# A change to a kernel

A Trainium2 kernel in raw Bass. Each change is traced through the code before it is run; then its result is given, and at the end why.

## The inputs

From the reference program:

~~~python
D_MODEL = 1024
BATCH = 1
SEQ = 1024
DEPTH = 1
DEC_BATCH = 8
DEC_SEQ = 1
PAST_LEN = 8192
PAGE_SIZE = 128
D_MIX = D_MODEL
C_A = D_MIX // 2
C_B = D_MIX - C_A
HEAD_A = 64
H_A = C_A // HEAD_A
LORA_DECAY = 32
LORA_AAA = 32
LORA_GATE = 96
N_SHIFT = 3 * C_A + LORA_DECAY + LORA_AAA + LORA_GATE
N_IN = N_SHIFT + 2 * C_B
SPLIT_A = (C_A, 2 * C_A, 3 * C_A, 3 * C_A + LORA_DECAY, 3 * C_A + LORA_DECAY + LORA_AAA)
CONV_W = 4
LRU_BLOCKS = 8
LRU_BW = C_B // LRU_BLOCKS
LRU_C = 8.0
N_GROUPS = 4
EXP_PER_GROUP = 4
N_EXPERTS = N_GROUPS * EXP_PER_GROUP
TOP_K = 2
D_EXPERT = 256
ALPHA = (2 * DEPTH) ** 0.25
BETA = (8 * DEPTH) ** -0.25
LN_EPS = 1e-5
GN_EPS = 64e-5
kernel_name = "hymba_rwkv7_rglru_hmoe_deepnorm_step"
~~~

The reference program's inputs, by name, type and shape:

~~~text
x_prompt: float32 [1, 1024, 1024]
x_sample: float32 [8, 1, 1024]
c_prompt: float32 [1, 1024]
c_sample: float32 [8, 1024]
state_wkv: float32 [1, 8, 8, 64, 64]
state_shift: float32 [1, 8, 1024]
state_conv: float32 [1, 8, 3, 512]
state_lru: float32 [1, 8, 512]
w_ada: float32 [1, 1024, 6144]
b_ada: float32 [1, 6144]
w_in: float32 [1, 1024, 2720]
mu_shift: float32 [1, 1696]
w0: float32 [1, 512]
w_decay_up: float32 [1, 32, 512]
a0: float32 [1, 512]
w_a_up: float32 [1, 32, 512]
w_g_up: float32 [1, 96, 512]
k_k: float32 [1, 512]
k_a: float32 [1, 512]
r_k: float32 [1, 8, 64]
lnx_gain: float32 [1, 512]
lnx_bias: float32 [1, 512]
conv_w: float32 [1, 4, 512]
conv_b: float32 [1, 512]
w_rgate: float32 [1, 8, 64, 64]
b_rgate: float32 [1, 512]
w_igate: float32 [1, 8, 64, 64]
b_igate: float32 [1, 512]
lru_lambda: float32 [1, 512]
w_out: float32 [1, 1024, 1024]
ln1_gain: float32 [1, 1024]
ln1_bias: float32 [1, 1024]
w_router_group: float32 [1, 1024, 4]
b_router_group: float32 [1, 4]
w_router_expert: float32 [1, 1024, 16]
b_router_expert: float32 [1, 16]
w_exp_gate: float32 [1, 16, 1024, 256]
w_exp_up: float32 [1, 16, 1024, 256]
w_exp_down: float32 [1, 16, 256, 1024]
ln2_gain: float32 [1, 1024]
ln2_bias: float32 [1, 1024]
~~~

## The kernel

This version passes the check below. Parts that the changes do not touch are left out, as marked.

~~~python
from contextlib import ExitStack
import numpy as np
import concourse.bass as bass
from concourse import mybir
ALU = mybir.AluOpType
ACT = mybir.ActivationFunctionType
F32 = mybir.dt.float32
I32 = mybir.dt.int32
U32 = mybir.dt.uint32
AX_X = mybir.AxisListType.X
P = 128
D_MODEL = 1024
KC = D_MODEL // P
SEQ = 1024
DEC = 8
NTOK = SEQ + DEC
NCOL = NTOK + DEC
NJ = 4
HEAD = 64
CHUNK = 64
HALF = 512
GRP = 256
PAD = 3
# ... lines 24 to 30 left out
MOD0 = 8
# ... lines 32 to 44 left out
def build(nc, x_all, c_t, shift_t, wkv0, conv0, lru0, state_conv, w_ada, b_ada, w_in, w_lo, prm, mu_lo,
# ... lines 46 to 52 left out
    with ExitStack() as ctx:
        def sb(name, shape, stack=ctx):
# ... lines 55 to 57 left out
        ps = ctx.enter_context(nc.psum_tensor("ps", [P, 8, 512], F32))
        arena = ctx.enter_context(nc.sbuf_tensor("arena", [P, ARENA], F32))
        at = [0]
        def take(n):
            at[0] += n
            assert at[0] <= ARENA
            return arena[:, at[0] - n:at[0]]
# ... lines 65 to 68 left out
        yT = v3(take(KC * NTOK), KC)
        modT = v3(take(48 * 9), 48)
        ident = take(P)
        blk_ones = take(P)
# ... lines 73 to 78 left out
        before = take(P)
# ... lines 80 to 90 left out
        S = v3(take(2 * P), 2)
# ... lines 92 to 97 left out
        psm = take(3 * NJ * DEC).rearrange("p (q j b) -> p q j b", q=3, j=NJ)
        pgs = v3(take(NJ * DEC), NJ)
        pxs = v3(take(NJ * DEC), NJ)
        base = at[0]
# ... lines 102 to 112 left out
        mod_mm = sem("mod_mm")
        mod_out = sem("mod_out")
# ... lines 115 to 123 left out
        win_out = sem("win_out")
        lora_shifted = sem("lora_shifted")
        lora_tanh = sem("lora_tanh")
        lora_ready = sem("lora_ready")
        outs = sem("outs")
# ... lines 129 to 136 stand in the diff
                   "dt_out", "ak_out", "de_out", "tok_out", "akv_out", "d2_out", "d4_out", "d8_out",
                   "p1_out", "p2_out", "p3_out", "nt_out", "f_out", "z0_out", "f2_out", "z1_out",
# ... lines 139 to 142 left out
        SAMP = {}
# ... lines 144 to 188 left out
        y_ready = sem("y_ready")
        y_stored = [sem(f"y_stored{i}") for i in range(2)]
# ... lines 191 to 197 stand in the diff
        wa_up = take(512)[0:64]
        g_up = take(512)[0:96]
# ... lines 200 to 212 stand in the diff
                o = g * GB
                self.c0 = g * GRP
                self.b = 4 * g
                def take(n):
                    nonlocal o
                    o += n
                    return grpb[:, o - n:o]
# ... lines 220 to 240 left out
                return ps[:, self.b + i, :]
        grp = [Grp(0), Grp(1)]
        ada = [grpb[:, 2048 * i:2048 * (i + 1)].rearrange("p (k m) -> p k m", k=KC) for i in range(2)]
        xn = ([work[:, D_MODEL * i:D_MODEL * (i + 1)] for i in range(5)] +
              [grpb[:, GB + D_MODEL * i:GB + D_MODEL * (i + 1)] for i in range(4)])
        cs = work[:, 5 * D_MODEL:5 * D_MODEL + 72].rearrange("p (k b) -> p k b", k=KC)
        csg = work[:, 5 * D_MODEL + 72:5 * D_MODEL + 144].rearrange("p (k b) -> p k b", k=KC)
        at[0] = base
        x1 = v3(take(9 * D_MODEL), 9)
        rowb = v3(take(4 * D_MODEL), 4)
        lgt = v3(take(9 * 20), 9)
        rt_a = [v3(take(9 * 4), 9) for _ in range(8)]
        rt_s = [take(9) for _ in range(8)]
        pos1, pos2, pp1, pp2, psn = (take(9) for _ in range(5))
# ... lines 255 to 284 left out
        s_vr, s_sa, s_yr = (take(32) for _ in range(3))
        s_yrow = take(P)[0:32]
# ... lines 287 to 293 stand in the diff
        uu = v3(take(4 * P), 4)
        tcmp = v3(take(STEPS * NEXP), STEPS)
        at[0] = late
        exgu = [v3(arena[:, yT_at + 4096 * b:yT_at + 4096 * (b + 1)], KC) for b in range(2)]
        exdn = [v3(arena[:, 2048 * b:2048 * (b + 1)], 2) for b in range(2)]
        xg = v3(take(2 * D_MODEL), 2)
        xgt = [v3(take(D_MODEL), KC) for _ in range(2)]
# ... lines 301 to 307 left out
        V, A, T, G = nc.vector, nc.scalar, nc.tensor, nc.gpsimd
        HV = {**h, **g_, **samp}
        ROWS2 = (16, 32, 24, 40)
        def pcol(q, j):
            return par[:, q, j:j + 1]
        D_W0, D_A0, D_OKA, D_RG, D_IG, D_ML, D_NML, D_TMP = range(8)
        def dcol(q, j):
            return der[:, q, j:j + 1]
        @block.sync
        def _(sp):
            sp.dma_start(cs, c_t).then_inc(ld_cs, 16)
            for dst, src in ((par, prm), (mu_wa, mu_lo[0:64]), (mu_gd, mu_lo[64:160]), (bada, b_ada),
                             (wa_up, w_wa_up), (g_up, w_g_up)):
                sp.dma_start(dst, src).then_inc(ld_const, 16)
# ... lines 322 to 325 left out
            def load_mod(n):
                if n >= 2:
                    sp.wait_ge(mod_mm, n - 1)
# ... lines 329 to 337 left out
            sp.dma_start(hT[:, :, NTOK:NCOL], shift_t).then_inc(ld_prev, 16)
            for n in range(3):
                sp.dma_start(win[:, n % 3, :], w_in[n]).then_inc(ld_win[n % 3], 16)
# ... lines 341 to 343 left out
            for n in range(3, 5 * NJ):
                sp.wait_ge(win_mm, 3 * (n - 3 + 2) + 3)
                sp.dma_start(win[:, n % 3, :], w_in[n]).then_inc(ld_win[n % 3], 16)
            sp.wait_ge(win_mm, 3 * (5 * NJ + 2))
            sp.wait_ge(outs, 16 * 5)
            for k in range(KC):
                sp.dma_start(wout[:, k, :], w_out[k]).then_inc(ld_wout, 16)
            sp.wait_ge(HV["half_done"], 2 * NJ)
# ... lines 352 to 368 left out
            for i, (r0, rt) in enumerate(TILES):
# ... lines 370 to 372 left out
                if i == 6:
                    sp.wait_ge(outs, 16 * 8)
                    sp.wait_ge(ld_late, 16 * 10)
                    sp.dma_start(rows_s[0:DEC], mod_scr[:, 1:9, :].rearrange("n b c -> b n c")).then_inc(ld_late, 16)
# ... lines 377 to 395 left out
        def _(pool):
            def link(ins):
                chain_p.on(ins)
                pool.wait_ge(chain_p.sem, chain_p.n)
# ... lines 400 to 411 left out
            for n in range(2):
                for dst, src in ((rg, w_rg), (ig, w_ig)):
                    r0 = slice(64 * n, 64 * n + 64)
                    pool.dma_start(dst[r0, :, r0], src[:, r0, :].rearrange("j c d -> c j d")).then_inc(ld_samp, 16)
# ... lines 416 to 440 left out
            link(G.iota(iota_t, [[P, STEPS + 1]], base=0, channel_multiplier=0, allow_small_or_imprecise_dtypes=True))
            link(G.iota(tok_id, [[P, 9]], base=0, channel_multiplier=1, allow_small_or_imprecise_dtypes=True))
            select(valid[:, 8:9], [[1, 1]], ALU.is_ge, DEC - 1, -1)
            select(tok_id[:, 8:9], [[1, 1]], ALU.is_ge, DEC - 1, -1)
            G.tensor_scalar(blk_mean, blk_ones, 1.0 / HEAD, None, ALU.mult).then_inc(consts_ready, 1)
            pool.wait_ge(ht_dve, 9)
            pool.wait_ge(ht_act, 8)
# ... lines 448 to 454 stand in the diff
            pool.dma_start(s_Sf, wkv0).then_inc(ld_samp, 16)
            pool.dma_start(s_conv, conv0).then_inc(ld_samp, 16)
            pool.dma_start(s_lru0, lru0).then_inc(ld_samp, 16)
            pool.dma_start(wkvp_o.rearrange("j p v -> p j v"), sfin).then_inc(outs, 16)
# ... lines 459 to 478 left out
            pool.wait_ge(outs, 16 * 7)
            pool.wait_ge(*SAMP["s_y"])
            pool.dma_start(wkvs_o, s_Sf).then_inc(outs, 16)
# ... lines 482 to 487 left out
            pool.wait_ge(outs, 16 * 8)
            pool.dma_start(lru_o, lru_last).then_inc(outs, 16)
# ... lines 490 to 508 left out
            pool.wait_ge(outs, 16 * 9)
        @block.tensor
        def _(pe):
            bank = [ps[:, i, :] for i in range(8)]
            pe.wait_ge(silu_ready, 1)
            def mod_mms(n, bank_):
                pe.wait_ge(ld_ada[n % 2], 16 * (n // 2 + 1))
                for m in range(2):
                    for k in range(KC):
                        mm = T.matmul(ps[:, bank_, 16 * m:16 * m + 9], ada[n % 2][:, k, P * m:P * m + P],
                                      csg[:, k, :], start=(k == 0), stop=(k == KC - 1))
                mm.then_inc(mod_mm, 1)
# ... lines 521 to 523 left out
            pe.wait_ge(mod_out, MOD0)
# ... lines 525 to 531 left out
                                      xn[i][0:rt, P * k:P * k + P], ident[0:rt, 0:rt])
                tr_.then_inc(xn_turned, 1)
# ... lines 534 to 540 stand in the diff
                    for k in range(KC):
                        mm = T.matmul(ps[0:rows, c, 0:w], lhs(k), hT[:, k, c0:c0 + w],
                                      start=(k == 0), stop=(k == KC - 1))
# ... lines 544 to 552 stand in the diff
            pe.wait_ge(ld_const, 16 * 6)
            pe.wait_ge(ld_samp, 16 * 4)
# ... lines 555 to 585 stand in the diff
                                yield hh, a, slice(HEAD * hh, HEAD * hh + HEAD)
                    def stage(g, name, waits, products):
                        gi = 2 * it + g
                        for w in waits:
                            pe.wait_ge(HV[w], gi + 1)
                        for out, lhs, rhs in products:
                            mm = T.matmul(out, lhs, rhs, start=True, stop=True)
# ... lines 593 to 611 left out
                    for g in range(2):
                        q = grp[g]
                        pe.wait_ge(HV["ak_out"], 2 * it + g + 1)
# ... lines 615 to 667 left out
                    for g in range(2):
# ... lines 669 to 677 left out
                        for n in range(4):
# ... lines 679 to 690 left out
                            t_ = slice(P * a + HEAD * c, P * a + HEAD * c + HEAD)
                            T.matmul(q.bank(1)[:, t_], S[:, n % 2, :], q.rh[:, t_], start=False,
# ... lines 693 to 698 stand in the diff
            pe.wait_ge(HV["half_done"], 2 * NJ)
            for n in range(4):
                mm = T.transpose(bank[0][0:9 * KC, P * n:P * n + P],
                                 modT[:, ROWS2[n]:ROWS2[n] + KC, :].rearrange("p k b -> p (k b)"), ident)
            mm.then_inc(row_mm, 1)
            for b_, lhs, rhs in ((4, wa_up[0:32], pwa[0:32]), (5, wa_up[32:64], pwa[32:64]), (6, g_up, pgd)):
# ... lines 705 to 833 left out
        def _(act):
            def link(ins):
                chain_a.on(ins)
                act.wait_ge(chain_a.sem, chain_a.n)
            act.wait_ge(ld_cs, 16)
            A.activation(csg, cs, ACT.Tanh, scale=0.5).then_inc(cond_tanh, 1)
# ... lines 840 to 843 left out
            A.activation(der[:, D_TMP, :], der[:, D_TMP, :], ACT.Ln, bias=ones[:, 0:1]).then_inc(lam_ln, 1)
            for i, (r0, rt) in enumerate(TILES):
# ... lines 846 to 848 left out
                A.activation(sd[0:rt], mv[0:rt, 1:2], ACT.Sqrt, bias=eps[0:rt, 0:1]).then_inc(sd_ready, 1)
            act.wait_ge(mod_out, MOD0)
            for i, (r0, rt) in enumerate(TILES):
                if i < 8:
                    act.wait_ge(xn_turned, i + 1)
                    for k in range(4, 8):
# ... lines 855 to 871 stand in the diff
            A.activation(pwa[0:32, PAD:PAD + NTOK], pwa[0:32, PAD:PAD + NTOK], ACT.Tanh).then_inc(lora_tanh, 1)
            A.activation(pgd[:, PAD:PAD + NTOK], pgd[:, PAD:PAD + NTOK], ACT.Tanh, scale=0.5).then_inc(lora_tanh, 1)
            act.wait_ge(params_ready, 1)
# ... lines 875 to 910 stand in the diff
                    def two(g, b):
                        return ps[:, 4 * g + b:4 * g + b + 2, :].rearrange("p b x -> p (b x)")
                    for g in range(2):
                        q = grp[g]
                        act.wait_ge(HV["turned"], 2 * it + g + 1)
                        A.activation(q.vb, q.bank(3), ACT.Copy)
                        A.activation(q.kflat, q.bank(2)[:, 256:512], ACT.Copy)
                        A.activation(q.z_flat[:, 0:256], q.bank(2)[:, 0:256], ACT.Copy).then_inc(HV["tok_out"], 1)
# ... lines 919 to 931 left out
                    for g in range(2):
                        q = grp[g]
                        act.wait_ge(state_mm, 4 * (2 * it + g + 1))
                        A.activation(Y[:, q.c0:q.c0 + GRP], q.bank(1)[:, 0:GRP], ACT.Copy).then_inc(HV["y_out"], 1)
                    act.wait_ge(HV["centred"], it + 1)
                    A.activation(tmp, Y, ACT.Square).then_inc(HV["ysq_ready"], 1)
                    act.wait_ge(HV["var_mm"], it + 1)
                    A.activation(eP, ps[:, 1, :], ACT.Sqrt, bias=eps[:, 1:2]).then_inc(HV["gsd_ready"], 1)
            def tile_act(dst, src, f, scale, bias):
                for j in range(NJ):
                    s_ = dcol(scale, j) if isinstance(scale, int) else scale
                    last = A.activation(dst[:, j, :], src(j), f, scale=s_, bias=dcol(bias, j))
# ... lines 944 to 949 left out
            A.activation(s_g, ps[:, 6, 0:SN].rearrange("p (j b) -> p j b", j=NJ), ACT.Copy).then_inc(SAMP["s_wa"][0], 1)
# ... lines 951 to 954 left out
            tile_act(s_tr, lambda j: s_tr[:, j, :], ACT.Exp, D_NML, D_NML).then_inc(SAMP["s_lexp"][0], 1)
            act.wait_ge(*SAMP["s_lam"])
            A.activation(s_vecs[:, 1], s_lam, ACT.Exp).then_inc(SAMP["s_w"][0], 1)
            act.wait_ge(*SAMP["s_norm"])
            A.activation(s_t.rearrange("p j b -> p (j b)"), ps[:, 4, 0:SN], ACT.Sqrt).then_inc(SAMP["s_nrm"][0], 1)
            act.wait_ge(*SAMP["s_q"])
            A.activation(s_t2, s_t2, ACT.Sqrt).then_inc(SAMP["s_mult"][0], 1)
            A.activation(s_mu, pgs, ACT.Gelu_apprx_tanh).then_inc(SAMP["s_gelu"][0], 1)
            def h2t_copy(i):
# ... lines 964 to 967 left out
                for n in range(2):
                    last = A.activation(h2t[:, 4 * n:4 * n + 4, 0:rt],
                                        ps[:, 4 + n, :].rearrange("p (k t) -> p k t", k=4)[:, :, 0:rt], ACT.Copy)
                last.then_inc(h2t_out, 1)
            for i, (r0, rt) in enumerate(TILES):
                if i == 6:
                    act.wait_ge(*SAMP["s_cent"])
                    A.activation(s_t, s_y, ACT.Square).then_inc(SAMP["s_sqr"][0], 1)
                if i == 8:
                    h2t_copy(7)
                    act.wait_ge(*SAMP["s_var"])
                    A.activation(s_t1.rearrange("p j b -> p (j b)"), ps[:, 7, 0:SN], ACT.Sqrt,
                                 bias=eps[:, 1:2]).then_inc(SAMP["s_gsd"][0], 1)
                act.wait_ge(var_ready, 9 + 2 * i + 1)
                A.activation(sd[0:rt], mv[0:rt, 1:2], ACT.Sqrt, bias=eps[0:rt, 0:1]).then_inc(sd_ready, 1)
                act.wait_ge(var_ready, 9 + 2 * i + 2)
                A.activation(sd[0:rt], mv[0:rt, 1:2], ACT.Sqrt, bias=eps[0:rt, 0:1]).then_inc(sd_ready, 1)
# ... lines 985 to 988 left out
            A.activation(rt_a[0], rt_a[0], ACT.Exp).then_inc(ex_ready, 1)
            act.wait_ge(lg2_ready, 1)
            A.activation(rt_s[3], rt_s[3], ACT.Exp).then_inc(ex2_ready, 1)
            act.wait_ge(route_ready, 1)
            def rows_copy(s, b):
                act.wait_ge(xg_turned, s + 1)
                A.activation(xgt[b].rearrange("p k t -> p (k t)"), ps[:, 0:2, :].rearrange("p b x -> p (b x)"),
                             ACT.Copy).then_inc(xgt_out, 1)
# ... lines 997 to 999 left out
            def hidden_copy(s, b):
                act.wait_ge(hid_turned, s + 1)
                A.activation(hidt[b].rearrange("p c t -> p (c t)"), ps[:, 4 + b, 0:DEXP], ACT.Copy).then_inc(hidt_out, 1)
# ... lines 1003 to 1023 left out
            for i, (r0, rt) in enumerate(TILES):
                act.wait_ge(var_ready, 27 + i + 1)
                A.activation(sd[0:rt], mv[0:rt, 1:2], ACT.Sqrt, bias=eps[0:rt, 0:1]).then_inc(sd_ready, 1)
# ... lines 1027 to 1031 left out
        def _(dve):
            def link(ins):
                chain_v.on(ins)
                dve.wait_ge(chain_v.sem, chain_v.n)
            def done(ins, s_, n):
                ins.then_inc(s_, 1)
                dve.wait_ge(s_, n)
            TT, TS, STT = V.tensor_tensor, V.tensor_scalar, V.scalar_tensor_tensor
# ... lines 1040 to 1058 left out
            def mod_rows(n):
                dve.wait_ge(mod_mm, n + 1)
                src = ps[:, n, 0:32].rearrange("p (m b) -> p m b", m=2)[:, :, 0:9]
                TT(modT[:, 2 * n:2 * n + 2, :], src, bada[:, 2 * n:2 * n + 2].unsqueeze(2).to_broadcast([P, 2, 9]),
                   ALU.add).then_inc(mod_out, 1)
            def ht_tile(i):
                r0, rt = TILES[i]
                dve.wait_ge(xn_turned, i + 1)
                if i < 8:
                    for k in range(4):
                        last = TS(hT[:, k, r0:r0 + rt], ps[:, 2 * (i % 4), P * k:P * k + P],
                                  modT[:, 8 + k, 0:1], modT[:, k, 0:1], ALU.mult, ALU.add)
                else:
                    for b_ in range(2):
                        src = ps[:, 2 * (i % 4) + b_, :].rearrange("p (k t) -> p k t", k=4)[:, :, 0:DEC]
                        dst = hT[:, 4 * b_:4 * b_ + 4, SEQ:NTOK]
                        link(TT(dst, src, modT[:, 8 + 4 * b_:12 + 4 * b_, 1:9], ALU.mult))
                        last = TT(dst, dst, modT[:, 4 * b_:4 * b_ + 4, 1:9], ALU.add)
                last.then_inc(ht_dve, 1)
# ... lines 1078 to 1086 left out
            dve.wait_ge(mod_out, MOD0)
# ... lines 1088 to 1093 left out
            S0, S1 = PAD + SEQ, PAD + NTOK
            dve.wait_ge(win_out, 6)
            for b_, mu, rows in ((pwa, mu_wa, 64), (pgd, mu_gd, 96)):
                link(shift(b_, PAD + HALF, HALF, mu, rows))
                link(shift(b_, PAD, HALF, mu, rows))
                link(TT(tmp[0:rows, 0:DEC], b_[:, S1:S1 + DEC], b_[:, S0:S1], ALU.subtract))
                link(STT(out=b_[:, S0:S1], in0=tmp[0:rows, 0:DEC], scalar=mu, in1=b_[:, S0:S1], op0=ALU.mult,
                         op1=ALU.add))
            V.memset(rs, 0.0).then_inc(lora_shifted, 1)
# ... lines 1103 to 1167 stand in the diff
                        return m.unsqueeze(1).to_broadcast([P, 4, P])
                    def v4(ap):
                        return ap.rearrange("p h a t -> p (h a) t")
                    for g in range(2):
                        q = grp[g]
                        gi = 2 * it + g + 1
# ... lines 1174 to 1210 left out
                    for g in range(2):
# ... lines 1212 to 1217 left out
                        for n in range(4):
                            t_ = q.tt[:, n % 2, n // 2, :]
                            end = q.c0 + CHUNK * n + CHUNK - 1
                            last = STT(out=t_, in0=ident, scalar=eP[:, end:end + 1], in1=t_, op0=ALU.mult, op1=ALU.add)
                        done(last, HV["tt_out"], gi)
                    for g in range(2):
                        q = grp[g]
                        for n in range(4):
                            cur = 4 * (2 * it + g) + n + 1
                            dve.wait_ge(state_mm, cur)
                            done(TT(S[:, (n + 1) % 2, :], q.bank(2 + n % 2)[:, 256:384], blk_ones, ALU.mult),
                                 state_out, cur)
                    dve.wait_ge(HV["mean_mm"], n1)
                    done(TT(Y, Y, ps[:, 0, :], ALU.subtract), HV["centred"], n1)
                    dve.wait_ge(HV["gsd_ready"], n1)
                    link(V.reciprocal(eP, eP))
# ... lines 1234 to 1243 stand in the diff
            V.tensor_copy(mod_rows_sb, ps[0:9 * KC, 0, :]).then_inc(row_out, 1)
            dve.wait_ge(ld_samp, 16 * 7)
            link(TT(s_xc, s_conv[:, :, 0, :], pb(CW0), ALU.mult))
            for m in (1, 2, 3):
                link(TT(s_kk, s_conv[:, :, m, :] if m < 3 else pxs, pb(CW0 + m), ALU.mult))
                link(TT(s_xc, s_xc, s_kk, ALU.add))
            done(TT(s_xc, s_xc, pb(C_BIAS), ALU.add), *SAMP["s_conv"])
# ... lines 1251 to 1316 left out
            dve.wait_ge(outs, 16 * 7)
# ... lines 1318 to 1422 left out
            for n in range(18):
# ... lines 1424 to 1426 left out
                TS(uu[:, n % 4, :], iota_p, pp[:, n % 9:n % 9 + 1], None, ALU.is_equal).then_inc(hot_ready, 1)
# ... lines 1428 to 1466 left out
def kernel(x_prompt, x_sample, c_prompt, c_sample, state_wkv, state_shift, state_conv, state_lru,
# ... lines 1468 to 1475 left out
    def rows(w):
# ... lines 1477 to 1483 left out
    at = {"k": ca, "r": 0, "v": 2 * ca, "rec": sh + ca, "gate": sh}
    mu = np.asarray(mu_shift)[0]
    st = np.asarray(state_wkv)[0].reshape(DEC, NJ, 2, HEAD, HEAD)
    d = {
        "x_all": x,
        "c_t": c.reshape(9, KC, P).transpose(2, 1, 0),
        "shift_t": np.asarray(state_shift)[0].reshape(DEC, KC, P).transpose(2, 1, 0),
        "wkv0": st.transpose(1, 0, 2, 3, 4).reshape(P, 2048),
        "conv0": np.asarray(state_conv)[0].reshape(DEC, 3, NJ, P).transpose(3, 2, 1, 0),
        "lru0": np.asarray(state_lru)[0].reshape(DEC, NJ, P).transpose(2, 1, 0),
        "state_conv": np.asarray(state_conv)[0],
# ... lines 1495 to 1501 stand in the diff
            lnx_gain[0], lnx_bias[0], conv_w[0][0], conv_w[0][1], conv_w[0][2], conv_w[0][3], conv_b[0],
            b_rgate[0], b_igate[0], lru_lambda[0])], 1),
        "mu_lo": mu[3 * ca:].reshape(160, 1),
# ... lines 1505 to 1516 left out
    outs = {"y_all": (NTOK, D_MODEL), "wkvp_o": (NJ, P, P), "wkvs_o": (P, 2048), "shift_o": (P, KC, 9),
# ... lines 1518 to 1524 left out
    for name, shape in outs.items():
# ... lines 1526 to 1540 left out
~~~

## The check

Each version is built for the chip and then run in the instruction-level simulator with its race detector on. The run must end, and the outputs must be finite and agree with the reference within bounds. A version can fail by a data race, a semaphore race, a deadlock, NaN or inf, wrong values, a read of memory that it has not written, or a refusal by the build. The simulator fills memory that was never written with NaN and refuses most reads of bytes that still belong to an earlier tile.

## Change 1, to the kernel above

~~~diff
--- before.py
+++ after.py
@@ -129,8 +129,8 @@
         def names(*ns):
             return {n: sem(n) for n in ns}
         h = names("up_mm", "gate_mm", "norm_mm", "bonus_mm", "mean_mm", "var_mm",
-                  "ta_ready", "g_ready", "sq_ready", "nrm_ready", "exp_ready", "gates_tanh",
-                  "lru_exp", "lru_mult", "gelu_ready", "conv_ready", "cum_ready", "q_ready",
+                  "ta_ready", "sq_ready", "nrm_ready", "exp_ready", "gates_tanh",
+                  "lru_exp", "lru_mult", "conv_ready", "cum_ready", "q_ready",
                   "rkp_ready", "prep_done", "shifted", "bonus_out", "centred", "ysq_ready", "gsd_ready", "half_done")
         g_ = names("gram_b", "gram_k", "gram_l", "turned", "akv_mm", "d2_mm", "p2_mm", "p3_mm", "p4_mm",
                    "f_mm", "z1_mm", "z2_mm", "rt_mm",
@@ -191,7 +191,7 @@
         chain_v = Signal(ctx, nc, "chain_v")
         chain_a = Signal(ctx, nc, "chain_a")
         chain_p = Signal(ctx, nc, "chain_p")
-        pk, pr, pv, prec, pgate = (take(PAD + NCOL) for _ in range(5))
+        pk, pr, pv, prec = (take(PAD + NCOL) for _ in range(4))
         pwa = take(PAD + NCOL)[0:64]
         pgd = take(PAD + NCOL)[0:96]
         win = v3(take(3 * KC * P), 3)
@@ -200,13 +200,18 @@
         rg = v3(take(NJ * P), NJ)
         ig = v3(take(NJ * P), NJ)
         reset = take(HALF)
-        work = take(16 * HALF)
-        (tmp, lam, cum, eP, eN, aa, kk, k2, bb, AR0, AR1, Bh, Kh, rkp, gg, Y) = (
-            work[:, i * HALF:(i + 1) * HALF] for i in range(16))
-        AR = work[:, 9 * HALF:11 * HALF].rearrange("p (w t) -> p w t", w=2)
+        work = take(18 * HALF)
+        tmp, Y = work[:, 0:HALF], work[:, HALF:2 * HALF]
+        kept, ARs = [], []
+        for n in range(2):
+            o = (2 + 8 * n) * HALF
+            kept.append([work[:, o + i * HALF:o + (i + 1) * HALF] for i in range(8)])
+            ARs.append(work[:, o:o + 2 * HALF].rearrange("p (w t) -> p w t", w=2))
         GB = 5888
         grpb = take(2 * GB)
-        xc, tr, ti, t2, hs = (grpb[:, i * HALF:(i + 1) * HALF] for i in range(5))
+        gbuf = [grpb[:, i * HALF:(i + 1) * HALF] for i in range(22)]
+        lru_bufs = [gbuf[5 * n:5 * n + 5] for n in range(2)]
+        prep_bufs = [gbuf[10 + 6 * n:16 + 6 * n] for n in range(2)]
         wlo = grpb[:, 4096:4096 + KC * 160].rearrange("p (k m) -> p k m", k=KC)
         class Grp:
             def __init__(self, g):
@@ -287,7 +292,6 @@
         s_conv = take(3 * SN).rearrange("p (j r b) -> p j r b", j=NJ, r=3)
         s_lru0 = take(SN).rearrange("p (j b) -> p j b", j=NJ)
         mod_rows_sb = take(4 * P)[0:9 * KC]
-        assert at[0] <= base + 32845
         at[0] = late
         ge = take(9 * (STEPS + 1)).rearrange("p (i s) -> p i s", i=9)
         wt = take(2 * 9 * STEPS).rearrange("p (a i s) -> p a i s", a=2, i=9)
@@ -448,7 +452,7 @@
             pool.dma_start(shift_o, hT[:, :, SEQ - 1:NTOK]).then_inc(outs, 16)
             pool.dma_start(convs_o, state_conv[:, 1:3, :]).then_inc(outs, 16)
             for j in range(NJ):
-                pool.wait_ge(win_out, 6 + 15 * j + 12)
+                pool.wait_ge(win_out, 6 + 15 * j + 9)
                 pool.dma_start(conv_o[j], prec[:, PAD + SEQ - 3:PAD + NTOK]).then_inc(outs, 16)
             pool.wait_ge(HV["half_done"], 2 * NJ)
             pool.wait_ge(HV["y_out"], 16)
@@ -534,7 +538,7 @@
             pe.wait_ge(ht_dve, 9)
             pe.wait_ge(ht_act, 8)
             pe.wait_ge(ld_prev, 16)
-            def project(n, lhs, rows):
+            def project(n, lhs, rows, beside=None):
                 for c, (c0, w) in enumerate(COLS):
                     if n:
                         pe.wait_ge(win_out, 3 * (n - 1) + c + 1)
@@ -544,9 +548,10 @@
                     mm.then_inc(win_mm, 1)
                     m = MOD0 + 3 * n + c
                     if m < 24:
-                        if m >= MOD0 + 2:
-                            pe.wait_ge(mod_out, m - 1)
-                        mod_mms(m, 3 + m % 2)
+                        pe.wait_ge(mod_out, m)
+                        mod_mms(m, 7)
+                    if beside:
+                        beside(c)
             pe.wait_ge(ld_lo, 16)
             project(0, lambda k: wlo[:, k, 0:64], 64)
             project(1, lambda k: wlo[:, k, 64:160], 96)
@@ -555,31 +560,52 @@
             for j in range(NJ):
                 if j:
                     pe.wait_ge(HV["half_done"], 2 * j)
-                for q in range(5):
+                js = slice(P * j, P * j + P)
+                def project_tile(q, beside=None):
                     n = 5 * j + q
                     pe.wait_ge(ld_win[n % 3], 16 * (n // 3 + 1))
-                    project(n + 2, lambda k: win[:, n % 3, P * k:P * k + P], P)
+                    project(n + 2, lambda k: win[:, n % 3, P * k:P * k + P], P, beside)
+                def norms(c):
+                    if c == 1:
+                        for hf in range(2):
+                            pe.wait_ge(HV["ta_ready"], 2 * j + hf + 1)
+                            pe.wait_ge(HV["sq_ready"], 2 * j + hf + 1)
+                            T.matmul(bank[3 + 2 * hf], blk_ones, prep_bufs[hf][0], start=True,
+                                     stop=True).then_inc(HV["norm_mm"], 1)
+                def bonuses(c):
+                    if c == 1:
+                        for hf in range(2):
+                            pe.wait_ge(HV["gates_tanh"], 2 * j + hf + 1)
+                            pe.wait_ge(HV["rkp_ready"], 2 * j + hf + 1)
+                            T.matmul(bank[3 + 2 * hf], blk_ones, kept[hf][7], start=True,
+                                     stop=True).then_inc(HV["bonus_mm"], 1)
+                project_tile(0)
+                if j == 0:
+                    pe.wait_ge(lora_ready, 1)
+                for hf in range(2):
+                    t0 = PAD + hf * HALF
+                    T.matmul(bank[3 + 2 * hf], wa_up[0:32, js], pwa[0:32, t0:t0 + HALF], start=True, stop=True)
+                    T.matmul(bank[4 + 2 * hf], wa_up[32:64, js], pwa[32:64, t0:t0 + HALF], start=True,
+                             stop=True).then_inc(HV["up_mm"], 1)
+                project_tile(1, norms)
+                project_tile(2)
+                project_tile(3)
+                for hf in range(2):
+                    xc = lru_bufs[hf][0]
+                    pe.wait_ge(HV["conv_ready"], 2 * j + hf + 1)
+                    pe.wait_ge(HV["nrm_ready"], 2 * j + hf + 1)
+                    T.matmul(bank[3 + 2 * hf], rg[:, j, :], xc, start=True, stop=True)
+                    T.matmul(bank[4 + 2 * hf], ig[:, j, :], xc, start=True, stop=True).then_inc(HV["gate_mm"], 1)
+                project_tile(4, bonuses)
+                pe.wait_ge(HV["prep_done"], j + 1)
+                pe.wait_ge(win_out, 3 * (5 * j + 7))
                 for hf in range(2):
                     it = 2 * j + hf
                     t0 = PAD + hf * HALF
-                    js = slice(P * j, P * j + P)
-                    if it == 0:
-                        pe.wait_ge(lora_ready, 1)
-                    if it:
+                    AR0, AR1, bb, k2, Bh, Kh, eP, rkp = kept[hf]
+                    AR = ARs[hf]
+                    if hf:
                         pe.wait_ge(HV["half_done"], it)
-                    pe.wait_ge(win_out, 3 * (5 * j + 7))
-                    T.matmul(bank[3], wa_up[0:32, js], pwa[0:32, t0:t0 + HALF], start=True, stop=True)
-                    T.matmul(bank[4], wa_up[32:64, js], pwa[32:64, t0:t0 + HALF], start=True, stop=True)
-                    T.matmul(bank[5], g_up[:, js], pgd[:, t0:t0 + HALF], start=True, stop=True).then_inc(HV["up_mm"], 1)
-                    pe.wait_ge(HV["sq_ready"], it + 1)
-                    T.matmul(bank[6], blk_ones, tmp, start=True, stop=True).then_inc(HV["norm_mm"], 1)
-                    pe.wait_ge(HV["conv_ready"], it + 1)
-                    T.matmul(bank[0], rg[:, j, :], xc, start=True, stop=True)
-                    T.matmul(bank[1], ig[:, j, :], xc, start=True, stop=True).then_inc(HV["gate_mm"], 1)
-                    pe.wait_ge(HV["rkp_ready"], it + 1)
-                    T.matmul(bank[7], blk_ones, rkp, start=True, stop=True).then_inc(HV["bonus_mm"], 1)
-                    pe.wait_ge(HV["prep_done"], it + 1)
-                    pe.wait_ge(HV["bonus_out"], it + 1)
                     def heads():
                         for hh in range(2):
                             for a in range(2):
@@ -693,6 +719,7 @@
                                      stop=(n == 3), skip_group_check=True)
                             T.matmul(out, q.tt[:, c, a, :], S[:, n % 2, :], start=False, stop=True).then_inc(state_mm, 1)
                     pe.wait_ge(HV["y_out"], 2 * it + 2)
+                    T.matmul(bank[2], g_up[:, js], pgd[:, t0:t0 + HALF], start=True, stop=True)
                     T.matmul(bank[0], blk_mean, Y, start=True, stop=True).then_inc(HV["mean_mm"], 1)
                     pe.wait_ge(HV["ysq_ready"], it + 1)
                     T.matmul(bank[1], blk_mean, tmp, start=True, stop=True).then_inc(HV["var_mm"], 1)
@@ -855,17 +882,25 @@
                         last = A.activation(hT[:, k, r0:r0 + rt], ps[:, 1 + 2 * (i % 4), P * (k - 4):P * (k - 3)],
                                             ACT.Identity, bias=modT[:, k, 0:1], scale=modT[:, 8 + k, 0:1])
                     last.then_inc(ht_act, 1)
-            def project_out(n, dst):
+            def project_out(n, dst, beside=None, gate=None):
                 for c, (c0, w) in enumerate(COLS):
                     act.wait_ge(win_mm, 3 * n + c + 1)
-                    A.activation(dst[:, PAD + c0:PAD + c0 + w], ps[0:dst.shape[0], c, 0:w], ACT.Copy).then_inc(win_out, 1)
+                    if gate is None:
+                        A.activation(dst[:, PAD + c0:PAD + c0 + w], ps[0:dst.shape[0], c, 0:w], ACT.Copy).then_inc(win_out, 1)
+                    else:
+                        if c == 2:
+                            A.activation(pgs[:, gate, :], ps[:, c, SEQ - c0:NTOK - c0], ACT.Copy)
+                        w = min(w, SEQ - c0)
+                        A.activation(yT[:, NJ + gate, c0:c0 + w], ps[:, c, 0:w], ACT.Gelu_apprx_tanh).then_inc(win_out, 1)
                     m = MOD0 + 3 * n + c
                     if m < 24:
                         act.wait_ge(mod_mm, m + 1)
                         for a in range(2):
-                            last = A.activation(modT[:, 2 * m + a, :], ps[:, 3 + m % 2, 16 * a:16 * a + 9],
+                            last = A.activation(modT[:, 2 * m + a, :], ps[:, 7, 16 * a:16 * a + 9],
                                                 ACT.Identity, bias=bada[:, 2 * m + a:2 * m + a + 1])
                         last.then_inc(mod_out, 1)
+                    if beside:
+                        beside(c)
             project_out(0, pwa)
             project_out(1, pgd)
             act.wait_ge(lora_shifted, 1)
@@ -875,36 +910,48 @@
             for j in range(NJ):
                 if j:
                     act.wait_ge(HV["half_done"], 2 * j)
-                for q, dst in enumerate((pk, pr, pv, prec, pgate)):
-                    if q == 3 and j:
-                        act.wait_ge(outs, 16 * (2 + j))
-                    project_out(2 + 5 * j + q, dst)
+                def decays_norms(c):
+                    if c == 1:
+                        for hf in range(2):
+                            sq, lam, cum, eN, aa, kk = prep_bufs[hf]
+                            act.wait_ge(HV["cum_ready"], 2 * j + hf + 1)
+                            A.activation(kept[hf][6], cum, ACT.Exp)
+                            A.activation(lam, lam, ACT.Exp)
+                            A.activation(eN, cum, ACT.Exp, scale=-1.0).then_inc(HV["exp_ready"], 1)
+                        for hf in range(2):
+                            act.wait_ge(HV["norm_mm"], 2 * j + hf + 1)
+                            A.activation(prep_bufs[hf][5], ps[:, 3 + 2 * hf, :], ACT.Sqrt).then_inc(HV["nrm_ready"], 1)
+                project_out(2 + 5 * j, pk)
+                for hf in range(2):
+                    sq, lam, cum, eN, aa, kk = prep_bufs[hf]
+                    act.wait_ge(HV["up_mm"], 2 * j + hf + 1)
+                    A.activation(lam, ps[:, 3 + 2 * hf, :], ACT.Tanh, scale=0.5, bias=dcol(D_W0, j))
+                    A.activation(aa, ps[:, 4 + 2 * hf, :], ACT.Tanh, scale=0.5, bias=dcol(D_A0, j)).then_inc(HV["ta_ready"], 1)
+                act.wait_ge(HV["shifted"], j + 1)
+                for hf in range(2):
+                    o = PAD + hf * HALF
+                    A.activation(prep_bufs[hf][0], pk[:, o:o + HALF], ACT.Square,
+                                 scale=pcol(K_K, j)).then_inc(HV["sq_ready"], 1)
+                project_out(3 + 5 * j, pr, decays_norms)
+                if j:
+                    act.wait_ge(outs, 16 * (2 + j))
+                project_out(4 + 5 * j, prec)
+                project_out(5 + 5 * j, pv)
+                for hf in range(2):
+                    xc, tr, ti, t2, hs = lru_bufs[hf]
+                    act.wait_ge(HV["gate_mm"], 2 * j + hf + 1)
+                    link(A.activation(tr, ps[:, 3 + 2 * hf, :], ACT.Tanh, scale=0.5, bias=dcol(D_RG, j)))
+                    A.activation(ti, ps[:, 4 + 2 * hf, :], ACT.Tanh, scale=0.5, bias=dcol(D_IG, j)).then_inc(HV["gates_tanh"], 1)
+                    link(A.activation(t2, tr, ACT.Tanh, scale=dcol(D_ML, j), bias=dcol(D_ML, j)))
+                    A.activation(tr, tr, ACT.Exp, scale=dcol(D_NML, j), bias=dcol(D_NML, j)).then_inc(HV["lru_exp"], 1)
+                project_out(6 + 5 * j, None, gate=j)
+                for hf in range(2):
+                    act.wait_ge(HV["q_ready"], 2 * j + hf + 1)
+                    t2 = lru_bufs[hf][3]
+                    A.activation(t2, t2, ACT.Sqrt).then_inc(HV["lru_mult"], 1)
                 for hf in range(2):
                     it = 2 * j + hf
-                    o = PAD + hf * HALF
-                    cols = slice(o, o + HALF)
-                    if it:
-                        act.wait_ge(HV["half_done"], it)
-                    act.wait_ge(HV["up_mm"], it + 1)
-                    A.activation(lam, ps[:, 3, :], ACT.Tanh, scale=0.5, bias=dcol(D_W0, j))
-                    A.activation(aa, ps[:, 4, :], ACT.Tanh, scale=0.5, bias=dcol(D_A0, j)).then_inc(HV["ta_ready"], 1)
-                    A.activation(gg, ps[:, 5, :], ACT.Copy).then_inc(HV["g_ready"], 1)
-                    act.wait_ge(HV["shifted"], j + 1)
-                    A.activation(tmp, pk[:, cols], ACT.Square, scale=pcol(K_K, j)).then_inc(HV["sq_ready"], 1)
-                    act.wait_ge(HV["norm_mm"], it + 1)
-                    A.activation(kk, ps[:, 6, :], ACT.Sqrt).then_inc(HV["nrm_ready"], 1)
-                    act.wait_ge(HV["gate_mm"], it + 1)
-                    link(A.activation(tr, ps[:, 0, :], ACT.Tanh, scale=0.5, bias=dcol(D_RG, j)))
-                    A.activation(ti, ps[:, 1, :], ACT.Tanh, scale=0.5, bias=dcol(D_IG, j)).then_inc(HV["gates_tanh"], 1)
-                    link(A.activation(t2, tr, ACT.Tanh, scale=dcol(D_ML, j), bias=dcol(D_ML, j)))
-                    A.activation(tr, tr, ACT.Exp, scale=dcol(D_NML, j), bias=dcol(D_NML, j)).then_inc(HV["lru_exp"], 1)
-                    act.wait_ge(HV["cum_ready"], it + 1)
-                    A.activation(eP, cum, ACT.Exp)
-                    A.activation(lam, lam, ACT.Exp)
-                    A.activation(eN, cum, ACT.Exp, scale=-1.0).then_inc(HV["exp_ready"], 1)
-                    act.wait_ge(HV["q_ready"], it + 1)
-                    A.activation(t2, t2, ACT.Sqrt).then_inc(HV["lru_mult"], 1)
-                    A.activation(pgate[:, cols], pgate[:, cols], ACT.Gelu_apprx_tanh).then_inc(HV["gelu_ready"], 1)
+                    eP = kept[hf][6]
                     def out(g, name, wait, dst, src):
                         act.wait_ge(HV[wait], 2 * it + g + 1)
                         A.activation(dst, src, ACT.Copy).then_inc(HV[name], 1)
@@ -1103,65 +1150,102 @@
             dve.wait_ge(lora_tanh, 2)
             done(TS(pgd[:, PAD:S1], pgd[:, PAD:S1], 0.5, 0.5, ALU.mult, ALU.add), lora_ready, 1)
             for j in range(NJ):
-                dve.wait_ge(win_out, 6 + 15 * j + 9)
-                for q, (b_, mu) in enumerate(((pk, MU_K), (pr, MU_R), (pv, MU_V))):
+                def shift_tile(q, b_, mu):
                     link(shift(b_, PAD + HALF, HALF, pcol(mu, j)))
                     link(shift(b_, PAD, HALF, pcol(mu, j)))
                     link(TT(tmp[:, 0:DEC], b_[:, S1:S1 + DEC], b_[:, S0:S1], ALU.subtract))
-                    link(STT(out=psm[:, q, j, :], in0=tmp[:, 0:DEC], scalar=pcol(mu, j), in1=b_[:, S0:S1],
-                             op0=ALU.mult, op1=ALU.add))
-                dve.wait_ge(win_out, 6 + 15 * j + 15)
-                link(V.tensor_copy(pxs[:, j, :], prec[:, S0:S1]))
-                done(V.tensor_copy(pgs[:, j, :], pgate[:, S0:S1]), HV["shifted"], j + 1)
+                    return STT(out=psm[:, q, j, :], in0=tmp[:, 0:DEC], scalar=pcol(mu, j), in1=b_[:, S0:S1],
+                               op0=ALU.mult, op1=ALU.add)
+                def chunks(ap):
+                    return ap.rearrange("p (c t) -> p c t", t=CHUNK)
+                def ends(eP):
+                    return chunks(eP)[:, :, CHUNK - 1:CHUNK].to_broadcast([P, HALF // CHUNK, CHUNK])
+                dve.wait_ge(win_out, 6 + 15 * j + 3)
+                done(shift_tile(0, pk, MU_K), HV["shifted"], j + 1)
                 V.memset(S[:, 0, :], 0.0).then_inc(s_zero, 1)
                 for hf in range(2):
-                    it = 2 * j + hf
-                    n1 = it + 1
-                    o = PAD + hf * HALF
-                    cols = slice(o, o + HALF)
-                    link(TS(xc, prec[:, o - 3:o - 3 + HALF], pcol(CW0, j), pcol(C_BIAS, j), ALU.mult, ALU.add))
-                    for m in (1, 2):
-                        link(STT(out=xc, in0=prec[:, o - 3 + m:o - 3 + m + HALF], scalar=pcol(CW0 + m, j), in1=xc,
-                                 op0=ALU.mult, op1=ALU.add))
-                    done(STT(out=xc, in0=prec[:, cols], scalar=pcol(CW3, j), in1=xc, op0=ALU.mult, op1=ALU.add),
-                         HV["conv_ready"], n1)
+                    n1 = 2 * j + hf + 1
+                    sq, lam, cum, eN, aa, kk = prep_bufs[hf]
                     dve.wait_ge(HV["ta_ready"], n1)
                     link(TS(lam, lam, -0.5 * DECAY, -0.5 * DECAY, ALU.mult, ALU.add))
                     link(TS(aa, aa, 0.5, 0.5, ALU.mult, ALU.add))
                     link(V.tensor_tensor_scan(cum, reset, lam, 0.0, ALU.mult, ALU.add))
                     done(TT(lam, cum, lam, ALU.subtract), HV["cum_ready"], n1)
+                for hf in range(2):
+                    n1 = 2 * j + hf + 1
+                    o = PAD + hf * HALF
+                    cols = slice(o, o + HALF)
+                    sq, lam, cum, eN, aa, kk = prep_bufs[hf]
+                    AR0, AR1, bb, k2, Bh, Kh, eP, rkp = kept[hf]
                     dve.wait_ge(HV["nrm_ready"], n1)
                     link(TS(kk, kk, 1e-12, None, ALU.max))
                     link(V.reciprocal(kk, kk))
                     link(STT(out=kk, in0=pk[:, cols], scalar=pcol(K_K, j), in1=kk, op0=ALU.mult, op1=ALU.mult))
-                    link(TS(tmp, aa, pcol(K_A, j), dcol(D_OKA, j), ALU.mult, ALU.add))
-                    link(TT(k2, pk[:, cols], tmp, ALU.mult))
-                    done(STT(out=rkp, in0=pr[:, cols], scalar=pcol(R_K, j), in1=k2, op0=ALU.mult, op1=ALU.mult),
-                         HV["rkp_ready"], n1)
+                    link(TS(sq, aa, pcol(K_A, j), dcol(D_OKA, j), ALU.mult, ALU.add))
+                    link(TT(k2, pk[:, cols], sq, ALU.mult))
                     link(TT(bb, kk, aa, ALU.mult))
                     dve.wait_ge(HV["exp_ready"], n1)
                     link(STT(out=AR0, in0=kk, scalar=-1.0, in1=lam, op0=ALU.mult, op1=ALU.mult))
+                    link(TT(bb, bb, eN, ALU.mult))
+                    link(TT(chunks(Bh), chunks(bb), ends(eP), ALU.mult))
+                dve.wait_ge(win_out, 6 + 15 * j + 6)
+                link(shift_tile(1, pr, MU_R))
+                for hf in range(2):
+                    n1 = 2 * j + hf + 1
+                    o = PAD + hf * HALF
+                    cols = slice(o, o + HALF)
+                    AR0, AR1, bb, k2, Bh, Kh, eP, rkp = kept[hf]
+                    done(STT(out=rkp, in0=pr[:, cols], scalar=pcol(R_K, j), in1=k2, op0=ALU.mult, op1=ALU.mult),
+                         HV["rkp_ready"], n1)
                     link(TT(AR1, pr[:, cols], eP, ALU.mult))
-                    link(TT(bb, bb, eN, ALU.mult))
-                    link(TT(k2, k2, eN, ALU.mult))
-                    ends = eP.rearrange("p (c t) -> p c t", t=CHUNK)[:, :, CHUNK - 1:CHUNK].to_broadcast([P, HALF // CHUNK, CHUNK])
-                    link(TT(Bh.rearrange("p (c t) -> p c t", t=CHUNK), bb.rearrange("p (c t) -> p c t", t=CHUNK), ends, ALU.mult))
-                    done(TT(Kh.rearrange("p (c t) -> p c t", t=CHUNK), k2.rearrange("p (c t) -> p c t", t=CHUNK), ends, ALU.mult),
-                         HV["prep_done"], n1)
-                    dve.wait_ge(HV["bonus_mm"], n1)
-                    done(TT(rkp, ps[:, 7, :], pv[:, cols], ALU.mult), HV["bonus_out"], n1)
+                    link(TT(k2, k2, prep_bufs[hf][3], ALU.mult))
+                    link(TT(chunks(Kh), chunks(k2), ends(eP), ALU.mult))
+                dve.wait_ge(win_out, 6 + 15 * j + 9)
+                if j == 0:
+                    dve.wait_ge(mod_mm, 24)
+                for hf in range(2):
+                    o = PAD + hf * HALF
+                    xc = lru_bufs[hf][0]
+                    link(TS(xc, prec[:, o - 3:o - 3 + HALF], pcol(CW0, j), pcol(C_BIAS, j), ALU.mult, ALU.add))
+                    for m in (1, 2):
+                        link(STT(out=xc, in0=prec[:, o - 3 + m:o - 3 + m + HALF], scalar=pcol(CW0 + m, j), in1=xc,
+                                 op0=ALU.mult, op1=ALU.add))
+                    done(STT(out=xc, in0=prec[:, o:o + HALF], scalar=pcol(CW3, j), in1=xc, op0=ALU.mult, op1=ALU.add),
+                         HV["conv_ready"], 2 * j + hf + 1)
+                link(V.tensor_copy(pxs[:, j, :], prec[:, S0:S1]))
+                dve.wait_ge(win_out, 6 + 15 * j + 12)
+                link(shift_tile(2, pv, MU_V))
+                for hf in range(2):
+                    n1 = 2 * j + hf + 1
+                    xc, tr, ti, t2, hs = lru_bufs[hf]
                     dve.wait_ge(HV["lru_exp"], n1)
                     link(TS(ti, ti, 0.5, 0.5, ALU.mult, ALU.add))
                     link(TT(ti, ti, xc, ALU.mult))
                     link(TS(hs, t2, 1.0, None, ALU.add))
                     link(V.reciprocal(hs, hs))
                     done(STT(out=t2, in0=t2, scalar=2.0, in1=hs, op0=ALU.mult, op1=ALU.mult), HV["q_ready"], n1)
+                for hf in range(2):
+                    n1 = 2 * j + hf + 1
+                    o = PAD + hf * HALF
+                    dve.wait_ge(HV["bonus_mm"], n1)
+                    done(TT(kept[hf][7], ps[:, 3 + 2 * hf, :], pv[:, o:o + HALF], ALU.mult), HV["bonus_out"], n1)
+                for hf in range(2):
+                    n1 = 2 * j + hf + 1
+                    xc, tr, ti, t2, hs = lru_bufs[hf]
                     dve.wait_ge(HV["lru_mult"], n1)
                     link(TT(ti, ti, t2, ALU.mult))
                     link(V.tensor_tensor_scan(hs, tr, ti, lru_last[:, j, 0:1] if hf else 0.0, ALU.mult, ALU.add))
                     link(V.tensor_copy(lru_last[:, j, 0:1], hs[:, HALF - 1:HALF]))
-                    dve.wait_ge(HV["gelu_ready"], n1)
-                    link(TT(yT[:, NJ + j, HALF * hf:HALF * hf + HALF], hs, pgate[:, cols], ALU.mult))
+                    dve.wait_ge(win_out, 6 + 15 * j + 15)
+                    y_ = yT[:, NJ + j, HALF * hf:HALF * hf + HALF]
+                    last = TT(y_, hs, y_, ALU.mult)
+                    if hf == 0:
+                        link(last)
+                done(last, HV["prep_done"], j + 1)
+                for hf in range(2):
+                    it = 2 * j + hf
+                    n1 = it + 1
+                    AR0, AR1, bb, k2, Bh, Kh, eP, rkp = kept[hf]
                     def banks2(g, b_, w):
                         return ps[:, 4 * g + b_:4 * g + b_ + 2, 0:w]
                     def four(m):
@@ -1234,10 +1318,9 @@
                     link(TT(Y, Y, eP, ALU.mult))
                     link(TS(Y, Y, pcol(LNX_G, j), pcol(LNX_B, j), ALU.mult, ALU.add))
                     link(TT(Y, Y, rkp, ALU.add))
-                    dve.wait_ge(HV["g_ready"], n1)
                     if hf:
                         link(V.tensor_copy(sfin[:, j, :], S[:, 0, :]))
-                    done(TT(yT[:, j, HALF * hf:HALF * hf + HALF], Y, gg, ALU.mult), HV["half_done"], n1)
+                    done(TT(yT[:, j, HALF * hf:HALF * hf + HALF], Y, ps[:, 2, :], ALU.mult), HV["half_done"], n1)
             def pb(q):
                 return par[:, q, :].unsqueeze(2).to_broadcast([P, NJ, DEC])
             dve.wait_ge(row_mm, 1)
@@ -1495,7 +1578,7 @@
         "w_ada": np.asarray(w_ada)[0].reshape(KC, P, 24, 256).transpose(2, 1, 0, 3).reshape(24, P, 2048),
         "b_ada": tiles(b_ada[0]),
         "w_in": np.stack([rows(wi[:, at[q] + P * j:at[q] + P * j + P]).reshape(P, KC * P)
-                          for j in range(NJ) for q in ("k", "r", "v", "rec", "gate")]),
+                          for j in range(NJ) for q in ("k", "r", "rec", "v", "gate")]),
         "w_lo": rows(wi[:, 3 * ca:sh]).reshape(P, KC * 160),
         "prm": np.stack([tiles(v) for v in (
             mu[0:ca], mu[ca:2 * ca], mu[2 * ca:3 * ca], w0[0], a0[0], k_k[0], k_a[0], np.asarray(r_k)[0].reshape(-1),
~~~

### Trace

1. Hunks in order.
- Names: `g_ready` and `gelu_ready` go.
- `pgate` goes. `work` becomes 18 × 512, split into `tmp`, `Y` and `kept[0]`, `kept[1]` (eight buffers each). `grpb` is cut into 22 `gbuf` slices, used as `lru_bufs` and `prep_bufs`.
- A size assert goes.
- The pool's `conv_o` wait becomes +9.
- PE `project` gains `beside`. Conditioning matmuls use bank 7 and wait `mod_out >= m`.
- PE: decay, norm, gate and bonus products use banks 3 to 6, between and inside projections. The g product moves to bank 2, late.
- ACT: `project_out` gains `beside` and `gate`, and the activations are spread out.
- DVE: shifts, decay, preparation, conv and LRU are reordered. The last multiply reads `ps[:, 2, :]`.
- Host: the weight order is k, r, rec, v, gate.

2. Space. `pgate` frees 3 + 1040 = 1043 floats and `work` grows by 1024, so the total falls by 19 floats. `gbuf` ends at 22 × 512 = 11264, inside 2 × 5888 = 11776. The later phases restart at `base` or `late`, so the removed assert guards only the sample layout, whose sum cannot be formed from the printed lines.

3. Order of weights. The host stacks k, r, rec, v, gate. ACT evacuates `pk`, `pr`, `prec`, `pv`, then gate, with indices 2+5j to 6+5j. For j = 0 `prec` is complete at `win_out` 6+9 = 15, which both the pool and the DVE conv wait for. ACT overwrites `prec` for j = 1 only after `outs >= 48`. This closes.

4. Bank 7 handshake. m = 8 + 3n + c runs from 8 (n=0, c=0) to 23 (n=5, c=0). PE waits `mod_out >= m`, so block m-1 has been evacuated. For m = 8 this is `MOD0`, and `pe.wait_ge(ht_dve, 9)` and `ht_act` 8 cover the transposes that used bank 7. ACT evacuates `ps[:, 7, ...]` after `mod_mm >= m+1`. The two columns-of-nine groups start one after the other, so the second start clears only finished bits. No collision here.

5. Does the new PE/ACT interleaving deadlock for j = 0? PE: project n=2, the up products, project n=3; after c=1 `norms` waits `ta_ready` and `sq_ready` 1 and 2. ACT issues these before `project_out(3, ...)`, once `up_mm` and `shifted` arrive; DVE gives `shifted` at `win_out` 9. ACT then does c=0 and c=1, finishes m=18, and waits `cum_ready` and `norm_mm`; DVE and PE supply both. Gates: DVE's conv waits `mod_mm >= 24`, which PE reaches at n=5, c=0, before its wait on `conv_ready`. Bonus: PE waits `gates_tanh` at n=6, c=1, and ACT gives it before `project_out(6...)`. No cycle appears.

6. Which older tenants of `grpb` does the new layout meet? `ada` is 0..4096, `wlo` 4096..5376, and the late `xn` tiles 5888..9984.
`prep_bufs[0][0]` is `gbuf[10]`, 5120..5632, over the tail of `wlo`. ACT writes it after `win_mm` 9, past both `wlo` projections at 6. `xn` is dead after the transposes.
`lru_bufs` cover 0..5120, over `ada`. The first writer is `xc`, behind `dve.wait_ge(mod_mm, 24)`, and the other members follow through `gate_mm`. That half of the overlap is guarded.

7. Which older tenants of `work` does it meet? `xn[0..4]` take 0..5120, `cs` takes 5120..5192, and `csg` takes `work[:, 5 * D_MODEL + 72:5 * D_MODEL + 144]`, that is 5192..5264. `csg` is the moving operand of every `mod_mms`, up to m=23.
The new split: `tmp` 0..512, `Y` 512..1024, `kept[0]` from 2 × 512 = 1024 to 5120, `kept[1]` from (2+8) × 512 = 5120. So `kept[1][0]`, named `AR0` for hf=1, is 5120..5632 and contains all of `csg`.
In the old code 5120 was `AR1`, written only in the preparation, behind `win_out` 21, which is beyond m=23. What holds the new write back?

8. The write, j=0, hf=1: `link(STT(out=AR0, in0=kk, scalar=-1.0, in1=lam, ...))`. Before it DVE waits `win_out` 9, `ta_ready` 2, `nrm_ready` 2 and `exp_ready` 2. The `mod_mm >= 24` wait stands later in the program, after the `pr` section.
ACT raises `exp_ready` 2 and `nrm_ready` 2 in `decays_norms(1)`, in project n=3 after c=1, when m = 8+9+1 = 18 has been evacuated. So DVE is ordered after conditioning block 18 only.
PE still has to run m=19 (n=3, c=2), 20, 21, 22 (n=4) and 23 (n=5, c=0), all reading `csg[:, k, :]`.

9. Could PE be ordered ahead or behind by another wait? For m=19 to 23 PE waits on `win_out`, `mod_out`, `ld_ada` and `ld_win`. ACT in `project_out(3)` c=2 and `project_out(4)` waits on `win_mm`, `mod_mm` and, only when j is nonzero, `outs`. None of these carries DVE's `AR0` write to PE or PE's later reads to DVE. The next DVE-to-PE signal is `conv_ready`, after m=23. `sp` loads `ada` behind `mod_mm`, which gives DVE time to arrive first. A DVE write and PE reads of the same SBUF columns are therefore unordered, and if the write lands first, blocks 19 to 23 of `modT` are computed from `AR0` values.

10. Does hf=0 meet `csg`? `kept[0]` ends at 5120, so `eP`, `Bh` and the rest miss it. ACT's `kept[1][6]` is at 8192, also clear. Only `AR0` of hf=1 overlaps.

11. Remaining places. Late g product in bank 2: PE waits `y_out` 2it+2. Group 0's DVE reads of `q.bank(2)` precede the `state_out` counts that the group 1 chain needs; part of that chain is left out. `half_done` follows DVE's read of bank 2, and the next tenant waits for `half_done`. The gate path writes `yT[:, NJ+gate]` and `pgs`; DVE waits `win_out` 21 before multiplying. `COLS` is left out, so the width of `min(w, SEQ - c0)` in the last block cannot be confirmed; the slice form suggests c0 below 1024.

12. Weighing. No deadlock or space fault shows. The overlap of `kept[1][0]` with `csg` is unordered on every schedule, so the race detector should report it; wrong modulation values would be its consequence. The forecast is a data race between DVE's `AR0` write and PE's conditioning matmuls.

Verdict before the run: it fails with a data race (chance of passing: 4 in 100).

### Result

The version failed with a data race.

~~~text
RaceCondition: Single-core race (core 0)
WRITE(arena) without proper synchronization with prior op READ(arena) which is PE instruction #511, but this WRITE is only synchronized with PE instructions through #470.
Prior Instruction I-1284 :  PE Matmult out=[dt.float32@ps_set+3600:[[4096, 128], [1, 9]]] in=[dt.float32@arena_set+36861:[[53000, 128], [1, 9]], dt.float32@arena_set+41013:[[53000, 128], [1, 128]]] start_tensor_calc=True stop_tensor_calc=False tile_size=(128, 128) tile_position=(0, 0) 
Current Instruction I-6092 : DVE TensorScalarPtr wait:S[exp_ready]>=2 out=[dt.float32@arena_set+36789:[[53000, 128], [1, 512]]] in=[dt.float32@arena_set+51637:[[53000, 128], [1, 512]], -1, dt.float32@arena_set+49589:[[53000, 128], [1, 512]]] op0=AluOpType.mult reverse0=False op1=AluOpType.mult reverse1=False apply_transpose=False is_tensor_scalar_addr=False is_scalar_tensor_tensor=True is_tensor_tensor_scan=False negate_second_output=False  update:S[chain_v]++1
~~~

## Trying a fix

Steps 7 to 9 found it. With `work` at 31669, the message's read at 36861 is `csg`, inside the `AR0` write at 36789. PE #511 is block 20's matmul; DVE is ordered only through #470, the second norm product. `csg` needs columns unused until block 23.

~~~diff
--- before.py
+++ after.py
@@ -249,6 +249,6 @@
         xn = ([work[:, D_MODEL * i:D_MODEL * (i + 1)] for i in range(5)] +
               [grpb[:, GB + D_MODEL * i:GB + D_MODEL * (i + 1)] for i in range(4)])
-        cs = work[:, 5 * D_MODEL:5 * D_MODEL + 72].rearrange("p (k b) -> p k b", k=KC)
-        csg = work[:, 5 * D_MODEL + 72:5 * D_MODEL + 144].rearrange("p (k b) -> p k b", k=KC)
+        cs = grpb[:, 22 * HALF:22 * HALF + 72].rearrange("p (k b) -> p k b", k=KC)
+        csg = grpb[:, 22 * HALF + 72:22 * HALF + 144].rearrange("p (k b) -> p k b", k=KC)
         at[0] = base
         x1 = v3(take(9 * D_MODEL), 9)
~~~

`cs` and `csg` move to `grpb` columns 11264 to 11408, past the last `gbuf`, past `xn` at 9984 and inside 11776. Only `Grp(1)` buffers can reach them among the views cut from `grpb`, and those are written after `prep_done`, hence after `mod_mm` 24. No wait or total changes, so no deadlock is added. The remaining risk is a second fault hidden by the first, in left-out group lines or in the late g product. Chance of passing: 84 in 100.

The patched version passed the check.

The pass confirms that the overlap was the fault and that the bank 7 handshake and the new interleaving hold in this check; the patched version was not run on a chip. The patch cures the fault: it adds no wait and gives up no part of the change. The forecast's "Only `Grp(1)` buffers can reach them", and when those are written, rest partly on left-out `Grp` lines. No other printed place needs the mend.

## Why change 1 failed

The rule is that a write must be ordered after every earlier read of the same columns by another engine. The Trainium skill's architecture overview calls unsynchronised concurrent access to the same memory a real hazard. Before change 1 these columns held `AR1`, written only behind `win_out` 21, past block 23.

On a chip. It could compute `modT` from `AR0` values (not run).

The trace in hindsight. The forecast was right. Steps 7 to 9 decided it, and they hold. Recounted: the total changes by 1024 − 1043 = −19 floats, `gbuf` ends at 11264, and `kept[1][6]` starts at 8192. Step 2's sample layout, step 11's `state_out` chain and step 11's `COLS` width rested on left-out lines. The patched version, which moves just `cs` and `csg`, settles those doubts for this check, as it does the bank 7 handshake of step 4 and the absence of deadlock in step 5.

To carry over. When a shared scratch area is recut and its first writes are moved earlier, list each older tenant of the same columns with its last reader on each engine. Check that every new first write is ordered after those readers. For a reader on another engine this takes a wait, direct or through a chain of waits, that stands before the write, not behind it.
